# A change to a kernel

A Trainium2 kernel in raw Bass. Each change is traced through the code before it is run; then its result is given, and at the end why.

## The inputs

From the reference program:

~~~python
D_MODEL = 1024
BATCH = 1
SEQ = 512
DEPTH = 1
DEC_BATCH = 8
DEC_SEQ = 8
PAST_LEN = 4096
PAGE_SIZE = 128
N_META = 16
D_LRU = 1024
LRU_BLOCKS = 16
LRU_BW = D_LRU // LRU_BLOCKS
LRU_CONV = 4
LRU_C = 8.0
ML_HEADS = 4
D_ML = 1024
ML_DH = D_ML // ML_HEADS
MLSTM_CHUNK = 64
D_FF = 2816
FFN_CONV = 3
N_IN = D_LRU + 4 * D_ML + 2 * ML_HEADS + 2 * D_MODEL
EPS = 1e-6
kernel_name = "hawk_mlstm_parallel_gated_convffn_step"
~~~

The reference program's inputs, by name, type and shape:

~~~text
x_prompt: float32 [1, 512, 1024]
x_sample: float32 [8, 8, 1024]
state_lru_conv: float32 [1, 8, 3, 1024]
state_lru_h: float32 [1, 8, 1024]
state_mlstm_C: float32 [1, 8, 4, 256, 256]
state_mlstm_n: float32 [1, 8, 4, 256]
state_mlstm_m: float32 [1, 8, 4]
state_ffn_conv: float32 [1, 8, 2, 5632]
meta_tokens: float32 [16, 1024]
norm1_g: float32 [1, 1024]
w_in: float32 [1, 1024, 7176]
b_in: float32 [1, 7176]
lru_conv_w: float32 [1, 4, 1024]
lru_conv_b: float32 [1, 1024]
lru_w_r: float32 [1, 16, 64, 64]
lru_b_r: float32 [1, 1024]
lru_w_i: float32 [1, 16, 64, 64]
lru_b_i: float32 [1, 1024]
lru_lambda: float32 [1, 1024]
mlstm_head_g: float32 [1, 1024]
w_branch_a: float32 [1, 1024, 1024]
w_branch_b: float32 [1, 1024, 1024]
w_out: float32 [1, 1024, 1024]
norm2_g: float32 [1, 1024]
w_up: float32 [1, 1024, 5632]
ffn_conv_w: float32 [1, 3, 5632]
ffn_conv_b: float32 [1, 5632]
w_down: float32 [1, 2816, 1024]
final_g: float32 [1024]
~~~

## The kernel

This version passes the check below. Parts that the changes do not touch are left out, as marked.

~~~python
import numpy as np
import concourse.bass as bass
from concourse import mybir
from contextlib import ExitStack
F32 = mybir.dt.float32
F32R = mybir.dt.float32r
ALU = mybir.AluOpType
ACT = mybir.ActivationFunctionType
AX = mybir.AxisListType
ds = bass.ds
D = 1024
P = 128
KT = D // P
SEQ, META = 512, 16
TP = SEQ + META
NB, LS = 8, 8
T = TP + NB * LS
# ... lines 18 to 21 left out
TT = -(-T // P)
# ... lines 23 to 41 left out
C_N1, C_N2, C_BIN, C_BGA, C_BGB, C_CW, C_CB, C_BR, C_BI = 0, 8, 16, 56, 64, 72, 104, 112, 120
# ... lines 43 to 47 left out
NROW = 15
# ... lines 49 to 66 left out
SPLIT = 2 * P
GATE_W = 32 + HEADS
def job(n):
    f, part = n % 8, n // 8
    return (f, 0, SPLIT) if part == 0 else (f, SPLIT, T)
PARTS = (1, 2, 0, 3)
TILES, T_NEXT = {}, T_HEAD0
for h_ in range(-1, HEADS):
# ... lines 75 to 78 left out
    elif h_ + 1 < HEADS:
# ... lines 80 to 104 left out
TW = TT * P
# ... lines 106 to 119 left out
TB = 4 * T
# ... lines 121 to 140 left out
class Chain:
# ... lines 142 to 152 left out
    def loop(self, first, last, per, body):
        start = self.n
        with self.eng.Fori(first, last) as i:
# ... lines 156 to 158 left out
            assert self.n == per, (self.n, per)
# ... lines 160 to 169 left out
def hybrid_layer(nc, a, o):
    w_in, b_in = a["w_in"][0], a["b_in"][0]
    ctx = ExitStack()
    with ctx:
        base = 16512
        def sb(name, shape, off, dt=F32):
            return nc.alloc_sbuf_tensor_at(name, shape, dt, offset=base + off)
        def sem(name):
            return ctx.enter_context(nc.semaphore(name))
        o_a = 6 * SLOT
        o_c = o_a + 16 * TB
        o_b = o_c + 8 * TB
        o_h = o_b + 8 * TB
        o_p = o_h + 85568
        stage = sb("stage", [P, 2, HK * P], 0)
        whi = sb("whi", [P, 2, HK * P], 2 * SLOT, F32R)
        wlo = sb("wlo", [P, 2, HK * P], 4 * SLOT, F32R)
        ulast = stage[:, 0, D:D + 8 * 27].rearrange("p (f n) -> p f n", n=27)
        hlast = stage[:, 0, D + 224:D + 224 + 72].rearrange("p (b f) -> p b f", f=8)
        xh = sb("xh", [P, 8, T], o_a, F32R)
        xl = sb("xl", [P, 8, T], o_a + 8 * TB, F32R)
        merged = sb("merged", [P, 8, T], o_c)
        hb = sb("hb", [P, 8, T], o_b)
        gs = sb("gate_scratch", [HEADS, 6, T], o_b)
        sq_tok = [sb(f"sq_tok{j}", [P, D], o_b + 4 * D * j) for j in range(2)]
# ... lines 195 to 201 stand in the diff
        assert 4 * D * TT + TB <= SB
        def head_slot(name, shape, off):
            return [sb(f"{name}{s}", shape, o_h + SB * s + off) for s in range(2)]
        q = head_slot("q", [P, 2, T], 0)
        k = head_slot("k", [P, 2, TW], 2 * TB)
        so = head_slot("sig_o", [P, 2, T], 2 * TB + 8 * TW)
        kt = head_slot("k_tok", [P, TT, DH], 4 * TB + 8 * TW)
        vt = head_slot("v_tok", [P, TT, VW], 4 * TB + 8 * TW + 5120)
        r = o_h + 2 * SB
        rows = sb("rows", [P, NROW, P], r)
        u = sb("u", [P, 8, UW], o_h + SB)
        hh = sb("hh", [P, 8, T], o_h + SB, F32R)
        bd = [sb("lru_w_r", [P, 8, P], o_h + SB + 32 * UW), sb("lru_w_i", [P, 8, P], o_p + 512 * NROW + 1024)]
        uc = sb("uc", [P, 8, UN], r)
        hl = sb("hl", [P, 8, UN], r, F32R)
        rg = sb("lru_r", [P, UN], r + 32 * UN)
        ig_ = [sb("lru_i0", [P, UN], r + 36 * UN), sb("lru_i1", [P, UN], r + 32320)]
        th = [sb("lru_tanh0", [P, UN], o_b + 6 * TB), sb("lru_tanh1", [P, UN], r + 40 * UN)]
        us = [sb("uc_swapped0", [P, UN], o_h + 2 * TB + 8 * TW), sb("uc_swapped1", [P, UN], o_h)]
# ... lines 221 to 225 left out
        cs = sb("c_sample", [P, 4, 2, DH], r + 2 * TB)
        cp0 = sb("c_prompt0", [P, 2, VW], r + 2 * TB + 8192)
        e1 = r + 2 * TB + 10272
        wt1 = sb("w_t1", [P, TW], e1 + TB)
        nt = sb("num_tok", [P, TT, VW], e1 + TB + 4 * TW)
        assert 2 * TB + 10272 + TB + 4 * TW + 4 * TT * VW <= 25152
# ... lines 232 to 234 left out
        assert 32320 + TB + 2 * SB <= 85568
        late = sb("c_late", [P, 2, 2, DH], o_h + 8 * TB)
# ... lines 237 to 252 left out
        ml = sb("ml", [P, 8, T], o_h + SB + 8 * TB, F32R)
        xsq = sb("x_sq", [P, 2, T], o_c)
        rbc = sb("rstd", [P, T], o_c + 2 * TB)
        fout = sb("f_out", [18 * FC_SET, FC, P], o_c + 3 * TB)
        gh = sb("gh", [P, HK, TD], o_h, F32R)
        gl = sb("gl", [P, HK, TD], o_h + HK * TB, F32R)
        r = o_h + 2 * HK * TB
# ... lines 260 to 263 left out
        pr = sb("product", [P, TD], o_c + 3 * TB + 8 * D)
        whi3 = sb("whi_third", [P, HK * P], o_p - 2 * SLOT, F32R)
        wlo3 = sb("wlo_third", [P, HK * P], o_p - SLOT, F32R)
        assert r + 72 * UPT <= o_p - 2 * SLOT
# ... lines 268 to 277 left out
        assert 16 * TW + 4 * TT * D <= 16 * TB
        fsq = [sb("fin_sum", [P, TW], o_a), sb("fin_sq0", [P, TW], o_a + 4 * TW), sb("fin_sq1", [P, TW], o_a + 8 * TW)]
        facc, f7 = fsq[0], sb("fin_last", [P, TW], o_a + 12 * TW)
        cols = sb("cols", [P, NROW * P], o_p)
        r = o_p + 512 * NROW
        ident = sb("ident", [P, P], r)
# ... lines 284 to 305 left out
        ring = ctx.enter_context(nc.psum_tensor("ring", [P, 2, 2, 512], F32))
        bank = ctx.enter_context(nc.psum_tensor("bank", [P, 4, 512], F32))
        wide = [ring[:, s].rearrange("p h t -> p (h t)") for s in range(2)]
        def X(n):
            return bank[:, n % 2, 272:272 + P]
        def Y(n):
            return bank[:, n % 2, 0:VW]
        def NU(n):
            return bank[:, n % 2, 400:432]
        ZP = bank[:, 2:4, 0:VW]
        by = bank[:, 2]
        def bank2(s):
            return bank[:, 2 * s:2 * s + 2].rearrange("p h t -> p (h t)")
        def of(z, t0=0, t1=T):
            return z[:, BEGIN + t0:BEGIN + t1]
        def of_first(z, t0=0, t1=T):
            return z[:, SPLIT + t0:SPLIT + t1]
        def ring_bank(n):
            return ring[:, n % 4 // 2, n % 2]
        def halves(m0):
            return (m0, HALF), (HALF, T)
        def turned(name, h):
            if h:
                return wide[TILES[name, h] % 2]
            return bank2(1 if name == "ltok" else 0)
        def ffn_out(n):
# ... lines 332 to 339 stand in the diff
        tile_done, tile_evicted = sem("tile_done"), sem("tile_evicted")
        x_in = [sem(f"x_in{i}") for i in range(TT)]
        rows_in = [sem("rows_in0"), sem("rows_in1")]
        gate_rows_in, x2_in = sem("gate_in"), sem("x2_in")
        const_done, xn_hi = sem("const_done"), sem("xn_hi")
        n1_in, gate_w_in, raw_done, diag_done, rb_psum, rb_ready, xn_lo, xn_lo_b, x_spill = (
            sem("n1_in"), sem("gate_w_in"), sem("raw_done"), sem("diag_done"), sem("rb_psum"), sem("rb_ready"),
            sem("xn_lo"), sem("xn_lo_b"), sem("x_spill"))
        rms_done, x_sq = sem("rms_done"), sem("x_sq")
        lam_abs, lam_exp, gate_abs, gate_exp, gates_ready = (
            sem("lam_abs"), sem("lam_exp"), sem("gate_abs"), sem("gate_exp"), sem("gates_ready"))
        us_in = [sem("us_in0"), sem("us_in1")]
        bd_in, negc_ready = sem("bd_in"), sem("negc_ready")
        bd_zero, conv_done, lru_ps, lru_sig, lru_exp, lru_q, lru_sq, lru_h, lru_hi, lru_lo_ = (
            sem("bd_zero"), sem("conv_done"), sem("lru_ps"), sem("lru_sig"), sem("lru_exp"), sem("lru_q"),
            sem("lru_sq"), sem("lru_h"), sem("lru_hi"), sem("lru_lo"))
        lc_done, lc_ready = sem("lc_done"), sem("lc_ready")
        c_in = [sem(f"c_in{n}") for n in range(C_SLOTS)]
        c_out = [sem(f"c_out{n}") for n in range(C_SLOTS)]
# ... lines 359 to 381 left out
        fin_sq, fin_acc, fin_gain, fin_first, fin_last, fin_sum, fin_root, fin_rms, fin_turned = (
            sem("fin_sq"), sem("fin_acc"), sem("fin_gain"), sem("fin_first"), sem("fin_last"), sem("fin_sum"),
            sem("fin_root"), sem("fin_rms"), sem("fin_turned"))
# ... lines 385 to 393 left out
        def _(sp):
# ... lines 395 to 409 left out
            def load_tile(dst, sems, i):
# ... lines 411 to 413 left out
                elif i < TT - 1:
# ... lines 415 to 456 left out
            def main_load(g):
# ... lines 458 to 462 left out
                elif g < 24:
# ... lines 464 to 611 left out
            for i in range(TT):
# ... lines 613 to 616 left out
                elif i < TT - 1:
# ... lines 618 to 625 left out
        def _(pool):
            st = Chain(pool, pool_step)
            st(pool.memset(ident[:, :], 0.0))
# ... lines 629 to 632 left out
            st.link(pool.affine_select(out=ident[:, :], in_=ident[:, :], compare_op=ALU.not_equal, fill=1.0, base=0,
# ... lines 634 to 643 left out
                c0 = 2 * PAIR * (b // 2) + PAIR + LS * (b % 2)
                m = mask[:, 1, c0:c0 + LS]
                st.link(pool.affine_select(out=m, in_=m, compare_op=ALU.is_ge, fill=NEG, base=-c0,
                                      pattern=[[0, LS]], channel_multiplier=1))
            for j in range(1, 4):
                st(pool.memset(mask[:, 1, 2 * PAIR * j:2 * PAIR * j + PAIR], NEG))
            st.wait()
            for j in range(1, 4):
                st(pool.memset(mask[2 * PAIR * j:2 * PAIR * j + PAIR, 1, :], NEG))
            st.wait()
            def lo(b, slot, n):
                pool.wait_ge(w_hi, b + 1)
                pool.tensor_tensor(wlo[:, slot, 0:n], stage[:, slot, 0:n], whi[:, slot, 0:n].bitcast(F32),
                                   ALU.subtract).then_inc(w_lo, 1)
            def los(b0, n, size):
                with pool.Fori(0, n // 2) as i:
                    for j in range(2):
                        lo(b0 + 2 * i + j, (b0 + j) % 2, size)
# ... lines 662 to 668 stand in the diff
            pool.wait_ge(w_hi, 1)
            pool.tensor_tensor(gate_columns(glo), gate_in_w.rearrange("p k (g h) -> p k g h", h=HEADS),
                               gate_columns(ghi).bitcast(F32), ALU.subtract).then_inc(w_lo, 1)
            for n in range(2, 8):
                xn_low(n)
            pool.wait_ge(w_lo, 2)
            lo(2, 0, D)
            los(3, B_WA + 5, D)
            pool.wait_ge(lru_h, 8)
            pool.wait_ge(lru_ps, 8)
            st(pool.memset(vt[0][:, :, DH:VW], 1.0))
            st(pool.memset(vt[1][:, :, DH:VW], 1.0))
            st(pool.memset(q[0][:, :, 0:M0], 0.0))
            st.wait()
            pool.memset(qz[:, :, :, :], 0.0).then_inc(qz_zero, 1)
            los(B_WA + 8, B_WB - B_WA - 8, D)
            lo(B_WB, B_WB % 2, D)
            pool.wait_ge(w_lo, B_WB + 2)
            los(B_WB + 2, B_FFN - B_WB - 2, D)
            for i in range(2 * B_HALF):
# ... lines 689 to 691 left out
                pool.tensor_tensor(l_[:, 0:n], stage[:, b % 2, 0:n], w_[:, 0:n].bitcast(F32), ALU.subtract
                                   ).then_inc(w_lo, 1)
        @block.scalar
        def _(act):
            st = Chain(act, act_step)
            def hi(b, slot, n, t, loaded):
# ... lines 698 to 700 left out
                act.activation(whi[:, slot, 0:n], stage[:, slot, 0:n], ACT.Copy).then_inc(w_hi, 1)
# ... lines 702 to 724 left out
                if i:
                    st.wait()
                st(act.activation(sq_tok[0][0:n, :], x_tok[0:n, i], ACT.Square, accum_out=ss[0:n, i:i + 1]))
                st.wait()
            def rms_of(i):
                n = P if i < TT - 1 else LAST
                if i % 2:
                    act.wait_ge(x_sq, i // 2 + 1)
                act.activation(rms[0:n, i:i + 1], ss[0:n, i:i + 1], ACT.Sqrt, scale=1.0 / D,
                               bias=eps[0:n]).then_inc(rms_done, 1)
            def raw_copy(n):
                f, t0, t1 = job(n)
                act.wait_ge(tile_done, T_XN + n + 1)
                act.activation(x_raw[:, f, t0:t1], ring_bank(n)[:, 0:t1 - t0], ACT.Copy).then_inc(raw_done, 1)
            def row_copy(part):
                t0, t1 = (0, SPLIT) if part == 0 else (SPLIT, T)
                act.wait_ge(rb_psum, part + 1)
                act.activation(rrow[:, t0:t1], bank[:, 3 - part, 0:t1 - t0], ACT.Copy).then_inc(rb_ready, 1)
# ... lines 743 to 749 stand in the diff
                    ins = act.activation(cols[:, P * m:P * m + ROWS[m]],
                                         wide[t % 2][:, P * (m - m0):P * (m - m0) + ROWS[m]], ACT.Copy)
                    if m < m1 - 1:
                        st(ins)
                    else:
                        ins.then_inc(tile_evicted, 1)
            square_tile(0)
            rms_of(0)
            act.wait_ge(tile_done, T_COLS + 1)
            act.activation(cols[:, C_N1:C_N1 + 8], ring_bank(3)[:, 0:8], ACT.Copy).then_inc(tile_evicted, 1)
            for n in range(4):
                raw_copy(n)
            rms_of(1)
            row_copy(0)
            square_tile(2)
            rms_of(2)
            for n in range(2):
                xn_high(n)
# ... lines 768 to 770 left out
            act.activation(gate_columns(ghi), gate_in_w.rearrange("p k (g h) -> p k g h", h=HEADS), ACT.Copy
# ... lines 772 to 800 left out
            st(act.activation(gs[:, 0, :], of_first(bank2(0))[0:HEADS], ACT.Identity, bias=gbias[:, 0:1]))
            act.wait_ge(tile_evicted, t)
            act.activation(gs[:, 1, :], of_first(bank2(0))[32:32 + HEADS], ACT.Copy).then_inc(tile_evicted, 1)
# ... lines 804 to 807 left out
            def lru_sigmoids(p):
# ... lines 809 to 815 left out
                st(act.activation(hu(rg[:, :]), bank[:, 0:2, 0:UH], ACT.Sigmoid, bias=cols[:, C_BR + p:C_BR + p + 1]))
                act.activation(hu(ig_[p % 2][:, :]), bank[:, 2:4, 0:UH], ACT.Sigmoid, bias=cols[:, C_BI + p:C_BI + p + 1]
# ... lines 818 to 825 left out
            def lru_split(p):
                act.wait_ge(lru_h, p + 1)
                st(act.activation(hh[:, p, 0:TP], uc[:, p, 0:TP], ACT.Copy))
                act.activation(hh[:, p, TP:T].rearrange("p (b l) -> p b l", l=LS),
                               uc_samples(p), ACT.Copy
# ... lines 831 to 847 left out
            def evict_u(g):
                t = T_U + g
                z = bank2(1)[:, SPLIT - BEGIN:] if g == 0 else wide[t % 2]
                bias = cols[:, C_BIN + g:C_BIN + g + 1]
# ... lines 852 to 863 left out
            def project(n):
# ... lines 865 to 867 left out
                if h == HEADS:
# ... lines 869 to 871 left out
                    evict(t, gbs[:, jj, M0:], of(z, M0), ACT.Sigmoid, bias=cols[:, C_BGB + jj:C_BGB + jj + 1])
                    return
                dst = (q[s], k[s], vf, so[s])[part]
                bias = cols[:, C_BIN + 8 * (part + 1) + 2 * h + j:][:, 0:1]
# ... lines 876 to 884 left out
                elif part == 0:
# ... lines 886 to 888 left out
            def k_tokens(h):
                t, s = TILES["ktok", h], h % 2
                evict(t, kt[s][:, 0:4].rearrange("p c d -> p (c d)"), turned("ktok", h)[:, 0:4 * DH], ACT.Copy)
            def v_tokens(h):
# ... lines 893 to 895 left out
                if h:
                    evict(TILES["vtok", h], dst, src, ACT.Copy)
                    act.wait_ge(tile_done, t + 1)
                else:
                    act.wait_ge(tile_done, t + 1)
                    st(act.activation(dst, src, ACT.Copy))
                st(act.activation(kt[s][:, 4], z[:, 0:DH], ACT.Copy))
                evict(t, vt[s][:, 4, 0:DH], z[:, DH:2 * DH], ACT.Copy)
# ... lines 904 to 912 left out
            for g in range(31):
# ... lines 914 to 919 left out
                elif g < 16:
# ... lines 921 to 923 left out
                    evict(t, merged[:, f, M0:], of(wide[t % 2], M0), ACT.Sigmoid, bias=cols[:, C_BGA + f:C_BGA + f + 1])
                elif g < 24:
# ... lines 926 to 928 left out
                    elif g == 22:
                        v_tokens(0)
                elif g == 24:
                    act.wait_ge(lc_done, 1)
                    st(act.activation(conv_out[:, :], bank2(0)[0:27, :], ACT.Copy))
                    act.activation(h_out[:, :], bank2(1)[0:72, 0:P], ACT.Copy).then_inc(lc_ready, 1)
            act.wait_ge(gt_done, 1)
            act.activation(guard, bank[:, 3, 0:4 * TT], ACT.Exp, scale=-1.0).then_inc(guard_ready, 1)
# ... lines 937 to 945 left out
            def hb_split(f):
                act.activation(xh[:, f, M0:], hb[:, f, M0:], ACT.Copy).then_inc(hb_hi, 1)
# ... lines 948 to 950 left out
            for h in range(HEADS):
                for n in range(8):
# ... lines 953 to 962 left out
                    if h + 1 < HEADS:
# ... lines 964 to 966 left out
                        elif n == 4:
# ... lines 968 to 973 left out
            def wb_pair(i):
                for j in range(2):
# ... lines 976 to 980 left out
                    act.activation(flat(mh[:, ds(f, 1), M0:]), flat(merged[:, ds(f, 1), M0:]), ACT.Copy).then_inc(m_hi, 1)
            wb_pair(0)
            act.wait_ge(n_turned, 1)
            act.activation(n_rows[:, :], by[0:72, 0:P], ACT.Copy).then_inc(n_ready, 1)
# ... lines 985 to 987 left out
            def ffn_hi(i):
# ... lines 989 to 992 left out
                act.activation(ffn_weight(i)[0][:, 0:n], stage[:, b % 2, 0:n], ACT.Copy).then_inc(w_hi, 1)
            def out_pair(i, final=False):
                for j in range(2):
                    b, t, f = B_OUT + 2 * i + j, T_OUT + 2 * i + j, 2 * i + j
                    if final and j:
# ... lines 998 to 1004 left out
                    act.activation(flat(xh[:, ds(f, 1), M0:]), flat(resid[:, ds(f, 1), M0:]), ACT.Copy,
                                   scale=cols[:, ds(f + C_N2, 1)]).then_inc(x2_hi, 1)
# ... lines 1007 to 1009 left out
            out_pair(3, final=True)
            def rms_root():
                act.wait_ge(ssum_done, 1)
                act.activation(rbc[:, M0:], of(bank2(0), M0), ACT.Sqrt, scale=1.0 / D, bias=eps).then_inc(frms, 1)
            rms_root()
            ffn_hi(2)
            for h in range(2):
# ... lines 1017 to 1020 left out
                def product_hi(k_):
                    act.wait_ge(prod_done, HK * h + k_ + 1)
                    act.activation(gh[:, k_], pr[:, :], ACT.Copy).then_inc(g_hi, 1)
# ... lines 1024 to 1037 left out
                else:
                    def square(m):
# ... lines 1040 to 1042 left out
                        act.activation((facc if m == 0 else fsq[1 + m % 2])[:, META:T], resid[:, m, META:], ACT.Square
                                       ).then_inc(fin_sq, 1)
                        act.wait_ge(fin_sq, m + 1)
                        act.activation(resid[:, m, META:], resid[:, m, META:], ACT.Copy,
                                       scale=cols[:, C_FG + m:C_FG + m + 1]).then_inc(fin_gain, 1)
# ... lines 1048 to 1055 left out
                    st(act.activation(flat(fout[:, 0:full]), bank2(0)[0:18 * FC_SET, 0:P * full], ACT.Copy))
                    st.wait()
                    act.activation(fout[0:rest, full], bank2(0)[0:rest, P * full:P * full + P], ACT.Copy
# ... lines 1059 to 1067 left out
            def last_square(n):
                t0, t1 = halves(META)[n]
                act.wait_ge(fin_first, n + 1)
                act.activation(fsq[2][:, t0:t1], resid[:, 7, t0:t1], ACT.Square).then_inc(fin_sq, 1)
            def root(n):
                i0, i1 = (0, 2) if n == 0 else (2, TT)
                act.wait_ge(fin_sum, n + 1)
                act.activation(rmsf[:, i0:i1], fsum[n], ACT.Sqrt, scale=1.0 / D, bias=eps).then_inc(fin_root, 1)
            def scale(i):
                n = P if i < TT - 1 else LAST
                act.wait_ge(fin_rms, 1 if i < 2 else 2)
                act.wait_ge(fin_turned, i + 1)
                act.activation(y[0:n, i, 0:512], final[i][0:n, 0:512], ACT.Copy, scale=rmsf[0:n, i:i + 1]
# ... lines 1081 to 1090 left out
        def _(dve):
            st = Chain(dve, dve_step)
            stt, ts, tt, cpy = dve.scalar_tensor_tensor, dve.tensor_scalar, dve.tensor_tensor, dve.tensor_copy
            def mul_add(out, in0, scalar, in1, op0=ALU.mult, op1=ALU.add):
                return stt(out=out, in0=in0, scalar=scalar, in1=in1, op0=op0, op1=op1)
            def square_tile(i, count):
                n = P if i < TT - 1 else LAST
                dve.wait_ge(x_in[i], 16 if i < TT - 1 else 32)
                dve.wait_ge(const_done, 2)
                if count:
                    dve.wait_ge(x_sq, count)
                stt(out=sq_tok[1][0:n, :], in0=x_tok[0:n, i], scalar=1.0, in1=x_tok[0:n, i], op0=ALU.mult,
                    op1=ALU.mult, accum_out=ss[0:n, i:i + 1]).then_inc(x_sq, 1)
            def rms_diag(i, roots):
                n = P if i < TT - 1 else LAST
                dve.wait_ge(rms_done, roots)
                st.link(dve.reciprocal(rms[0:n, i:i + 1], rms[0:n, i:i + 1]))
                ts(diag[i][0:n, 0:n], ident[0:n, 0:n], rms[0:n, i:i + 1], None, ALU.mult).then_inc(diag_done, 1)
            def xn_scaled(n):
# ... lines 1110 to 1125 stand in the diff
            dve.wait_ge(const_done, 2)
            rms_diag(0, 1)
            square_tile(1, 0)
            rms_diag(1, 2)
            dve.wait_ge(tile_evicted, T_XN)
            for n in range(4):
                xn_scaled(n)
            square_tile(3, 1)
            rms_diag(2, 3)
            rms_diag(3, 5)
            rms_diag(4, 5)
            for n in range(4, 8):
                xn_scaled(n)
            dve.wait_ge(w_hi, 2)
            dve.wait_ge(w_lo, 1)
            tt(wlo[:, 1, 0:D], stage[:, 1, 0:D], whi[:, 1, 0:D].bitcast(F32), ALU.subtract).then_inc(w_lo, 1)
            xn_scaled(8)
            xn_scaled(9)
# ... lines 1144 to 1159 left out
            def log1p_terms(z2, p, m0, m1):
                for m in range(m0, m1, -1):
                    st.link(mul_add(p, p, 1.0 / (2 * m + 1), z2, ALU.add, ALU.mult))
            def log1p_rest(y, z, z2, p, m0=LSE_TERMS - 1):
                log1p_terms(z2, p, m0, 0)
                st.link(mul_add(p, p, 1.0, z, ALU.add, ALU.mult))
                st.link(ts(z, p, 2.0, None, ALU.mult))
            dve.wait_ge(tile_evicted, T_COLS2 + 1)
            st(ts(qb, cols[:, C_BIN + 8:C_BIN + 16], 1.0 / 16, None, ALU.mult))
            for g in range(2):
                hist = cols[:, C_LC[g]:C_LC[g] + 96].rearrange("p (b l f) -> p f b l", l=LW - 1, f=8)
# ... lines 1171 to 1173 left out
            def lru_rates():
                L_ = cols[:, C_LAM:C_LAM + 8]
                mul_add(lam[0], L_, -1.0, L_, ALU.mult, ALU.max).then_inc(lam_abs, 1)
# ... lines 1177 to 1182 left out
                st(cpy(nst[:, 1:NS, :], cols[:, C_NS:C_NS + 64].rearrange("p (b n) -> p b n", n=8)))
            def conv(f):
# ... lines 1185 to 1187 left out
                w = [cols[:, C_CW + 8 * m + f:C_CW + 8 * m + f + 1] for m in range(LW)]
                st(cpy(ulast[:, f, :].rearrange("p (n l) -> p n l", l=LW - 1),
                       u[:, f, US - UGR:UW].rearrange("p (n l) -> p n l", l=UGR)[:, :, LS:]))
                st.link(ts(uc[:, f], u[:, f, 0:UN], w[0], cols[:, C_CB + f:C_CB + f + 1], ALU.mult, ALU.add))
                for m in range(1, LW - 1):
                    st.link(mul_add(uc[:, f], u[:, f, m:m + UN], w[m], uc[:, f]))
                mul_add(uc[:, f], u[:, f, LW - 1:UW], w[LW - 1], uc[:, f]).then_inc(conv_done, 1)
# ... lines 1195 to 1199 left out
            def lru_square(p):
# ... lines 1201 to 1207 left out
                mul_add(t_[:, :], rg[:, :], 1.0, t_[:, :], ALU.add, ALU.mult).then_inc(lru_q, 1)
            def lru_scan(p):
# ... lines 1210 to 1212 left out
                st(cpy(before(i_), cols[:, C_H0:C_H0 + 64].rearrange("p (b f) -> p b f", f=8)[:, :, p]))
# ... lines 1214 to 1219 left out
            def lru_lo(p):
                dve.wait_ge(lru_hi, p + 1)
                st.wait()
                x, rest = uc[:, p], cols[:, C_LC[0]:C_LC[0] + NB * LS]
                st(tt(hl[:, p, 0:TP], x[:, 0:TP], hh[:, p, 0:TP].bitcast(F32), ALU.subtract))
                st.wait()
                st.link(tt(rest.rearrange("p (b l) -> p b l", l=LS),
                           uc_samples(p), hh[:, p, TP:T].bitcast(F32).rearrange("p (b l) -> p b l", l=LS),
                           ALU.subtract))
                cpy(hl[:, p, TP:T], rest).then_inc(lru_lo_, 1)
            ig, f_, yy, s3, s4, s5 = (gs[:, m, :] for m in range(6))
            def gates_abs():
                dve.wait_ge(tile_evicted, T_GATE + 1)
                st.link(ts(f_, f_, gbias[:, 1:2], None, ALU.add))
                mul_add(yy, f_, -1.0, f_, ALU.mult, ALU.max).then_inc(gate_abs, 1)
# ... lines 1235 to 1237 left out
            def gates_log():
                log1p_rest(yy, s3, s4, s5, LSE_MID)
                st.link(ts(yy, f_, 0.0, None, ALU.min))
                st.link(tt(f_, yy, s3, ALU.subtract))
# ... lines 1242 to 1253 left out
            def gates_rows():
                A, M, Bc = yy, s4, s3
                st(dve.memset(gq[0:96 + HEADS, TP + PAIR:TW], 0.0))
                st.link(tt(A, Bc, M, ALU.subtract))
# ... lines 1258 to 1260 left out
                st(tt(gq[32:32 + HEADS, 0:N0], ig[:, 0:N0], Bc[:, 0:N0], ALU.subtract))
                st(tt(late_pairs(gq[32:32 + HEADS, N0:TW]), grouped(ig[:, N0:T], PAIR), grouped(Bc[:, N0:T], PAIR),
                      ALU.subtract))
# ... lines 1264 to 1291 left out
            for g in range(3, 24):
# ... lines 1293 to 1305 left out
                elif g == 20:
                    gates_log_first()
                elif g == 22:
                    log1p_terms(s4, s5, LSE_TERMS - 1, LSE_MID)
                elif g == 23:
# ... lines 1311 to 1339 left out
            def hb_rest(f):
                dve.wait_ge(hb_hi, f + 1)
                tt(xl[:, f, M0:], hb[:, f, M0:], xh[:, f, M0:].bitcast(F32), ALU.subtract).then_inc(hb_lo, 1)
            for h in range(HEADS):
# ... lines 1344 to 1368 left out
                for c in range(TT):
# ... lines 1370 to 1381 left out
                    def update_prompt():
# ... lines 1383 to 1388 left out
                        mul_add(cpr[:, :, :], cpr[:, :, :], ebc[:, last_:last_ + 1], ZP).then_inc(z_evicted, 1)
                    def update_sample(idx):
                        dve.wait_ge(z_done, kap + idx + 2)
                        C, col = state(h, idx).rearrange("p i v -> p (i v)"), TP + LS * ORDER[idx] + LS - 1
                        mul_add(C, C, ebc[:, col:col + 1], bank[:, idx % 4]).then_inc(z_evicted, 1)
# ... lines 1394 to 1424 left out
                    st.link(mul_add(ng, den, -1.0, den, ALU.mult, ALU.max))
                    st.link(mul_add(ng, guard[:, h:4 * TT:4], D_MAX, ng, ALU.min, ALU.max))
                    st.link(mul_add(ng, ng, EPS, ng, ALU.mult, ALU.mult))
                    dve.wait_ge(sq_done, n + 1)
                    mul_add(rtok, nss, 1.0 / DH, ng, ALU.mult, ALU.add).then_inc(var_done, 1)
# ... lines 1430 to 1440 left out
                    for j in range(2):
                        f = 2 * h + j
                        gcol = cols[:, C_HG + f:C_HG + f + 1]
# ... lines 1444 to 1446 left out
                        st(mul_add(hb[:, f, M0:N0], bank2(j)[:, M0:N0], gcol, so[s][:, j, M0:N0], ALU.mult, ALU.mult))
                        st.wait()
                        mul_add(grouped(hb[:, f, N0:T], PAIR), late_pairs(bank2(j)[:, N0:TW]), gcol,
# ... lines 1450 to 1455 left out
            tt(wlo[:, b % 2, 0:D], stage[:, b % 2, 0:D], whi[:, b % 2, 0:D].bitcast(F32), ALU.subtract).then_inc(w_lo, 1)
            def wb_pair(i):
                for j in range(2):
# ... lines 1459 to 1466 left out
                    tt(flat(ml[:, ds(f, 1), M0:]), flat(m_), flat(mh[:, ds(f, 1), M0:]).bitcast(F32), ALU.subtract
# ... lines 1468 to 1475 left out
            def out_pair(i):
                for j in range(2):
# ... lines 1478 to 1482 left out
                    mul_add(flat(xl[:, ds(f, 1), M0:]), flat(r_), cols[:, ds(f + C_N2, 1)],
                            flat(xh[:, ds(f, 1), M0:]).bitcast(F32), ALU.mult, ALU.subtract).then_inc(x2_lo, 1)
# ... lines 1485 to 1494 left out
            def accumulate(m):
                dve.wait_ge(fin_sq, m + 1)
                if m > 1:
                    dve.wait_ge(fin_acc, m - 1)
                tt(facc[:, META:T], facc[:, META:T], fsq[1 + m % 2][:, META:T], ALU.add).then_inc(fin_acc, 1)
            hist = cols[:, C_FC:C_FC + P * NB].rearrange("p (b c) -> p b c", c=P)
            for h in range(2):
# ... lines 1502 to 1514 left out
                def conv(k_, j):
                    ft = k_ + HK * h + UPT // 2 * j
                    U, c_ = up[:, j], cv[:, j, 0:CV_N]
                    w = [cols[:, C_FCW[m] + ft:C_FCW[m] + ft + 1] for m in range(FW)]
                    bias = cols[:, C_FCB + ft:C_FCB + ft + 1]
                    st.link(ts(c_, U[:, 0:CV_N], w[0], bias, ALU.mult, ALU.add))
                    st.link(mul_add(c_, U[:, 1:1 + CV_N], w[1], c_))
                    ins = mul_add(c_, U[:, 2:2 + CV_N], w[2], c_)
# ... lines 1523 to 1534 left out
                def product_lo(k_):
                    dve.wait_ge(g_hi, HK * h + k_ + 1)
                    tt(gl[:, k_], pr[:, :], gh[:, k_].bitcast(F32), ALU.subtract).then_inc(g_lo, 1)
# ... lines 1538 to 1552 left out
                for m in range(8):
# ... lines 1554 to 1558 left out
                    if h and m == 0:
                        for b_ in (facc, fsq[2], f7):
# ... lines 1561 to 1566 left out
            def last_add(n):
                t0, t1 = halves(META)[n]
# ... lines 1569 to 1572 left out
                tt(resid[:, 7, t0:t1], of(z, t0, t1), resid[:, 7, t0:t1], ALU.add).then_inc(fin_first, 1)
                dve.wait_ge(fin_first, n + 1)
                ts(f7[:, t0:t1], resid[:, 7, t0:t1], cols[:, C_FG + 7:C_FG + 8], None, ALU.mult).then_inc(fin_last, 1)
            def inverse(n):
                i0, i1 = (0, 2) if n == 0 else (2, TT)
                dve.wait_ge(fin_root, n + 1)
                dve.reciprocal(rmsf[:, i0:i1], rmsf[:, i0:i1]).then_inc(fin_rms, 1)
            def scale(i):
                n = P if i < TT - 1 else LAST
                dve.wait_ge(fin_rms, 1 if i < 2 else 2)
                dve.wait_ge(fin_turned, i + 1)
                ts(y[0:n, i, 512:], final[i][0:n, 512:], rmsf[0:n, i:i + 1], None, ALU.mult).then_inc(y_dve, 1)
            last_add(0)
            dve.wait_ge(fin_sq, 8)
            dve.wait_ge(fin_acc, 6)
            tt(facc[:, META:CUT], facc[:, META:CUT], fsq[2][:, META:CUT], ALU.add).then_inc(fin_acc, 1)
# ... lines 1589 to 1596 left out
        def _(pe):
            def begin(t):
                if not isinstance(t, int) or t >= 2:
                    pe.wait_ge(tile_evicted, t - 1)
            def split_product(z, slot, kn, xh_, xl_, wait_k=None, ks=None, weight=None, m0=0):
                wh, wl = weight or (whi[:, slot], wlo[:, slot])
                for kk in ks or range(kn):
                    if wait_k:
                        wait_k(kk)
                    for m, (w, x) in enumerate(((wh, xh_), (wh, xl_), (wl, xh_))):
                        for t0, t1 in halves(m0):
                            last = pe.matmul(of(z, t0, t1), w[:, kk * P:kk * P + P], x[:, kk, t0:t1],
                                             start=kk == 0 and m == 0, stop=kk == kn - 1 and m == 2)
                return last
            def gemm(b, t, bslot, tslot, kn, xh_, xl_, wait_k=None, m0=M0, free=None):
                pe.wait_ge(w_lo, b + 1)
                if free is None:
                    begin(t)
                else:
                    pe.wait_ge(tile_evicted, free)
                split_product(wide[tslot], bslot, kn, xh_, xl_, wait_k, m0=m0).then_inc(tile_done, 1)
# ... lines 1618 to 1623 stand in the diff
                                        rows[0:ROWS[m], m, :], ident[0:ROWS[m], 0:ROWS[m]])
                last.then_inc(tile_done, 1)
            def turn(n, tiles):
                f, t0, t1 = job(n)
                for i in tiles:
                    m = P if i < TT - 1 else LAST
                    pe.wait_ge(x_in[i], 32 if i in (0, TT - 1) else 16)
                    last = pe.transpose(ring_bank(n)[:, P * i - t0:P * i - t0 + m], x_tok[0:m, i, P * f:P * f + P],
                                        ident[0:m, 0:m])
                return last
            def part_step(z, M, wh, wl, kk, part):
                f, t0, t1 = job(8 * part + kk)
                pe.wait_ge(xn_lo_b if part else xn_lo, kk + 1)
                for m, (w, x) in enumerate(((wh, xh), (wh, xl), (wl, xh))):
                    last = pe.matmul(of_first(z, t0, t1)[0:M], w[:, M * kk:M * kk + M], x[:, f, t0:t1],
                                     start=kk == 0 and m == 0, stop=kk == KT - 1 and m == 2)
                return last
            def gate_step(part, kk):
                pe.wait_ge(w_lo, 1)
                return part_step(bank2(0), GATE_W, ghi, glo, kk, part)
            def first_step(part, kk):
                pe.wait_ge(w_lo, 2)
                pe.wait_ge(rb_ready, 2)
# ... lines 1647 to 1652 stand in the diff
                turn(n, [1]).then_inc(tile_done, 1)
            def rms_rows(part):
# ... lines 1655 to 1665 stand in the diff
            def late_turn(n):
# ... lines 1667 to 1672 stand in the diff
            late_turn(9)
            gate_step(0, 1)
            late_turn(10)
            late_turn(11)
            gate_step(0, 2)
            gate_step(0, 3)
            gate_step(0, 4)
            late_turn(12)
            gate_step(0, 5)
            late_turn(13)
            gate_step(0, 6)
            gate_step(0, 7)
            gate_step(1, 0)
            late_turn(14)
            first_step(0, 0)
            first_step(0, 1)
            gate_step(1, 1)
            late_turn(15)
# ... lines 1691 to 1706 left out
            def lru_gates(p):
# ... lines 1708 to 1713 left out
                if p == 0:
                    for g in range(2):
                        for hf in range(2):
                            last = pe.matmul(bank[:, 2 * g + hf, 0:UH], bd[g][:, p, :], uc[:, p, UH * hf:UH * hf + UH],
# ... lines 1718 to 1722 left out
                for hf in range(2):
                    c_ = slice(UH * hf, UH * hf + UH)
                    for g, k_, m_ in ((0, A, A), (0, B, B), (1, A, B), (1, B, A)):
                        x_ = us[p % 2][k_, c_] if g else uc[k_, p, c_]
                        last = pe.matmul(bank[m_, 2 * g + hf, 0:UH], bd[g][k_, p, m_], x_, start=True, stop=True,
                                         tile_position=(k_.start, m_.start), skip_group_check=True)
                last.then_inc(lru_ps, 1)
            for g in range(1, 16):
                if g in LRU_TURN:
                    lru_gates(LRU_TURN.index(g))
                gemm(B_U + g, T_U + g, (B_U + g) % 2, (T_U + g) % 2, KT, xh, xl, m0=0 if g < 8 else M0,
                     free=T_COLS2 + 1 if g == 1 else None)
            def fill(h, n, ks=range(KT)):
# ... lines 1736 to 1743 left out
                last = split_product(wide[proj_slot(h, n)], b % 2, KT, xh, xl, ks=ks, m0=m0)
# ... lines 1745 to 1749 left out
            def tokens(z, src, chunks, at=0):
                for c in chunks:
                    for jj in range(2):
                        last = pe.transpose(z[:, at + DH * (c - chunks[0]) + P * jj:][:, 0:P],
                                            chunk(src, jj, c), ident[:, :])
# ... lines 1755 to 1773 left out
            for n in range(8):
# ... lines 1775 to 1779 left out
                elif n == 6:
                    v_tokens(0)
            for f in range(8):
                t = T_WA + f
                gemm(B_WA + f, t, (B_WA + f) % 2, t % 2, KT, hh, hl, None if f else lambda kk: pe.wait_ge(lru_lo_, kk + 1))
                if f == 0:
                    pe.wait_ge(tile_evicted, TILES["ltok", 0] + 1)
                    for m in range(8):
                        pe.transpose(bank2(0)[0:27, P * m:P * m + P], ulast[:, m, :], ident[:, :])
                    pe.transpose(bank2(1)[0:72, 0:P], stage[:, 0, D + 224:D + 224 + 72], ident[:, :]).then_inc(lc_done, 1)
                elif f == 6:
                    pe.wait_ge(gates_ready, 1)
                    pe.wait_ge(lc_ready, 1)
                    for b_, r0 in ((2, 32), (3, 96)):
                        for c in range(TT):
                            last = pe.transpose(bank[:, b_, 4 * c:4 * c + HEADS], gq[r0:r0 + HEADS, P * c:P * c + P],
                                                ident[r0:r0 + HEADS, r0:r0 + HEADS])
# ... lines 1797 to 1800 left out
            for h in range(HEADS):
# ... lines 1802 to 1816 left out
                def values(c):
# ... lines 1818 to 1822 left out
                    def across(t0, M, done):
                        pe.wait_ge(qe_done, 6 * h + 6)
                        pe.wait_ge(z_evicted, kap)
                        for ii in range(2):
                            last = pe.matmul(Y(n)[0:M], qe[:, ii, t0:t0 + M], cp[s][:, ii, :], start=False,
                                             stop=done and ii == 1, skip_group_check=True)
                        return last
                    def outer():
# ... lines 1831 to 1834 left out
                        elif h:
# ... lines 1836 to 1867 left out
                    def outers(g):
                        kappa = NKW * h + TT + g
                        pe.wait_ge(kw_done, kappa + 1)
                        for ii in range(2):
                            for j in range(4):
                                rows_ = slice(32 * j, 32 * j + 32)
                                lz = pe.matmul(bank[:, j, DH * ii:DH * ii + DH], kw[kappa % 3][rows_, P * ii:P * ii + P],
# ... lines 1875 to 1887 left out
                    def turn_back(j):
                        pe.wait_ge(nt_scaled, TT * (h + 1))
                        pe.wait_ge(z_evicted, kap + 7 + 2 * j)
                        for i in range(TT):
                            last = pe.transpose(bank2(j)[:, P * i:P * i + P], nt[:, i, P * j:P * j + P], ident[:, :])
# ... lines 1893 to 1901 left out
                for c in range(TT):
# ... lines 1903 to 1906 left out
                    if h + 1 < HEADS:
                        if c == 1:
                            k_tokens(h + 1)
                        elif c == 3:
                            v_tokens(h + 1)
            for f in range(2):
                gemm(B_WB + f, T_WB + f, (B_WB + f) % 2, (T_WB + f) % 2, KT, xh, xl,
# ... lines 1914 to 1916 left out
            pe.transpose(by[0:72, 0:P], nst[:, :, :].rearrange("p b n -> p (b n)"), ident[:, :]).then_inc(n_turned, 1)
            for f in range(2, 8):
                t = T_WB + f
                gemm(B_WB + f, t, (B_WB + f) % 2, t % 2, KT, xh, xl)
# ... lines 1921 to 1925 left out
            def x2_arrived(kk):
                pe.wait_ge(x2_lo, kk + 1)
                if kk == 6:
                    pe.wait_ge(sq_sum, 1)
                    for t0, t1 in halves(M0):
                        last = pe.matmul(of(bank2(0), t0, t1), ones[:, :], rbc[:, t0:t1],
                                         start=True, stop=True)
                    last.then_inc(ssum_done, 1)
            def ffn_begin(n):
# ... lines 1935 to 1938 left out
                elif ffn_bank(n) < 2:
# ... lines 1940 to 1942 left out
            def ffn_steps(n, kn, xh_, xl_, ks, wait_k=None, m0=M0, at=0):
                w, l, z = *ffn_weight(n), ffn_out(n)
                for kk in ks:
                    if wait_k:
                        wait_k(kk)
                    for m, (w_, x_) in enumerate(((w, xh_), (w, xl_), (l, xh_))):
                        for t0, t1 in halves(m0):
                            last = pe.matmul(of(z, t0, t1), w_[:, kk * P:kk * P + P], x_[:, kk, t0 - at:t1 - at],
                                             start=kk == 0 and m == 0, stop=kk == kn - 1 and m == 2)
                return last
            for h in range(2):
                n0 = B_HALF * h
                for idx in range(2 * HK):
                    ffn_begin(n0 + idx)
                    ffn_steps(n0 + idx, KT, xh, xl, range(KT), x2_arrived if n0 + idx == 0 else None
# ... lines 1958 to 1968 left out
                for m in range(2, 7 if h else 8):
                    ffn_begin(d0 + m)
                    down_steps(m, range(HK)).then_inc(tile_done, 1)
                    if h and m == 2:
                        pe.wait_ge(tile_evicted, T_FFN + d0 + 1)
                        for n in range(FC):
                            ft, w_ = FC_SET * n, 18 * min(FC_SET, UPT - FC_SET * n)
                            last = pe.transpose(bank2(0)[0:w_, P * n:P * n + P],
                                                flast[:, ft:ft + w_ // 18].rearrange("p f r -> p (f r)"), ident[:, :])
                        last.then_inc(fc_done, 1)
            def sums(buf, tiles, start=True, stop=True):
                for i in tiles:
                    z = fsum[0][:, i:i + 1] if i < 2 else fsum[1][:, i - 2:i - 1]
                    last = pe.matmul(z, buf[:, P * i:P * i + P], ones[:, 0:1], start=start and i in (0, 2), stop=stop,
                                     skip_group_check=True)
                return last
            def turns(i, fs):
                n = P if i < TT - 1 else LAST
                for f in fs:
                    x_ = f7[:, P * i:P * i + n] if f == 7 else resid[:, f, P * i:P * i + n]
                    last = pe.transpose(final[i][0:n, P * f:P * f + P], x_, ident[:, :])
                return last
            def half_steps(part, ks):
                n = 2 * B_HALF - 1
                w, l, z = *ffn_weight(n), ffn_out(n)
                t0, t1 = halves(META)[part]
                for kk in ks:
                    for m, (w_, x_) in enumerate(((w, gh), (w, gl), (l, gh))):
                        last = pe.matmul(of(z, t0, t1), w_[:, kk * P:kk * P + P], x_[:, kk, t0 - META:t1 - META],
                                         start=kk == 0 and m == 0, stop=kk == HK - 1 and m == 2)
                return last
            ffn_begin(2 * B_HALF - 1)
            half_steps(0, range(HK)).then_inc(fin_half, 1)
            half_steps(1, range(3))
            pe.wait_ge(fin_gain, 7)
            pe.wait_ge(fc_evicted, 1)
            turns(0, range(7))
            turns(1, range(7))
            pe.wait_ge(tile_evicted, ffn_tile(1, 2 * HK + 6) + 1)
            pe.wait_ge(fin_acc, 7)
            sums(facc, range(2)).then_inc(fin_sum, 1)
            pe.wait_ge(fin_last, 1)
            turns(0, [7]).then_inc(fin_turned, 1)
# ... lines 2012 to 2028 stand in the diff
        "w_out", "norm2_g", "w_up", "ffn_conv_w", "ffn_conv_b", "w_down", "final_g"]
_OUTS = [("y_prompt", (1, SEQ, D)), ("y_sample", (NB, LS, D)),
         ("p_lru_conv", (1, 1, 3, D)), ("p_lru_h", (1, 1, D)), ("p_mlstm_C", (1, 1, HEADS, DH, DH)),
         ("p_mlstm_n", (1, 1, HEADS, DH)), ("p_mlstm_m", (1, 1, HEADS)), ("p_ffn_conv", (1, 1, 2, 2 * FF)),
         ("s_lru_conv", (1, NB, 3, D)), ("s_lru_h", (1, NB, D)), ("s_mlstm_C", (1, NB, HEADS, DH, DH)),
         ("s_mlstm_n", (1, NB, HEADS, DH)), ("s_mlstm_m", (1, NB, HEADS)), ("s_ffn_conv", (1, NB, 2, 2 * FF))]
def kernel(**inputs):
    import concourse.bacc as bacc
    from concourse.bass_utils import run_bass_kernel_spmd
    nc = bacc.Bacc("TRN2", target_bir_lowering=False, num_devices=1)
    arrays, a, o = {}, {}, {}
    for name in _INS:
        x = np.ascontiguousarray(inputs[name])
        arrays[f"in_{name}"] = x
        a[name] = nc.dram_tensor(f"in_{name}", x.shape, mybir.dt.from_np(x.dtype), kind="ExternalInput").ap()
    for name, shape in _OUTS:
        o[name] = nc.dram_tensor(f"out_{name}", shape, F32, kind="ExternalOutput").ap()
    hybrid_layer(nc, a, o)
    r = run_bass_kernel_spmd(nc, [arrays], core_ids=[0])
    return tuple(r.results[0][f"out_{name}"] for name, _ in _OUTS)
~~~

## The check

Each version is built for the chip and then run in the instruction-level simulator with its race detector on. The run must end, and the outputs must be finite and agree with the reference within bounds. A version can fail by a data race, a semaphore race, a deadlock, NaN or inf, wrong values, a read of memory that it has not written, or a refusal by the build. The simulator fills memory that was never written with NaN and refuses most reads of bytes that still belong to an earlier tile.

## Change 1, to the kernel above

~~~diff
--- before.py
+++ after.py
@@ -195,7 +195,8 @@
         resid = sb("resid", [P, 8, T], o_b)
         x_raw = sb("x_raw", [P, 8, T], o_c)
         diag = [sb(f"rms_diag{i}", [P, P], o_b + 8 * D + 512 * i) for i in range(TT)]
-        xn_full = [sb(f"xn_full{i}", [P, T - SPLIT], o_b + 8 * D + 512 * TT + 4 * (T - SPLIT) * i) for i in range(4)]
+        xn_full = [sb(f"xn_full{i}", [P, T - SPLIT], o_b + 8 * D + 512 * TT + 4 * (T - SPLIT) * i) for i in range(6)]
+        assert 8 * D + 512 * TT + 24 * (T - SPLIT) <= 8 * TB
         x_tok = sb("x_tok", [P, TT, D], o_h)
         rrow = sb("rms_row", [P, T], o_h + 4 * D * TT)
         SB = 6 * TB + 10272 + 384
@@ -332,8 +333,8 @@
             s = ffn_bank(n)
             return wide[(T_FFN + s) % 2] if s < 2 else bank2(s - 2)
         late_ring = [wide[(T_FFN + m) % 2] for m in range(2)]
-        final = [bank2(0), bank2(1), late_ring[1], late_ring[0], bank2(0)]
-        fsum = late_ring[0][:, 0:2], late_ring[0][:, 512:512 + TT - 2]
+        final = [bank2(0), bank2(1), late_ring[0], late_ring[1], bank2(0)]
+        fsum = late_ring[1][:, 0:2], late_ring[1][:, 4:4 + TT - 2]
         CUT = 2 * P
         w_loaded = [sem("w_loaded0"), sem("w_loaded1")]
         w_hi, w_lo = sem("w_hi"), sem("w_lo")
@@ -662,7 +663,7 @@
             def xn_low(n):
                 f, t0, t1 = job(n)
                 pool.wait_ge(xn_hi, n + 1)
-                pool.tensor_tensor(xl[:, f, t0:t1], xn_full[n % 4][:, 0:t1 - t0], xh[:, f, t0:t1].bitcast(F32),
+                pool.tensor_tensor(xl[:, f, t0:t1], xn_full[n % 6][:, 0:t1 - t0], xh[:, f, t0:t1].bitcast(F32),
                                    ALU.subtract).then_inc(xn_lo, 1)
             xn_low(0)
             xn_low(1)
@@ -743,7 +744,7 @@
             def xn_high(n):
                 f, t0, t1 = job(n)
                 act.wait_ge(tile_evicted, T_XN + n + 1)
-                act.activation(xh[:, f, t0:t1], xn_full[n % 4][:, 0:t1 - t0], ACT.Copy).then_inc(xn_hi, 1)
+                act.activation(xh[:, f, t0:t1], xn_full[n % 6][:, 0:t1 - t0], ACT.Copy).then_inc(xn_hi, 1)
             def columns(t, m0, m1):
                 act.wait_ge(tile_done, t + 1)
                 for m in range(m0, m1):
@@ -1110,16 +1111,16 @@
                 f, t0, t1 = job(n)
                 dve.wait_ge(rb_ready, n // 8 + 1)
                 dve.wait_ge(raw_done, n + 1)
-                if 4 <= n < 12:
-                    dve.wait_ge(xn_lo, n - 3)
-                elif n >= 12:
-                    dve.wait_ge(xn_lo_b, n - 11)
-                mul_add(xn_full[n % 4][:, 0:t1 - t0], ring_bank(n)[:, 0:t1 - t0], cols[:, C_N1 + f:C_N1 + f + 1],
+                if 6 <= n < 14:
+                    dve.wait_ge(xn_lo, n - 5)
+                elif n >= 14:
+                    dve.wait_ge(xn_lo_b, n - 13)
+                mul_add(xn_full[n % 6][:, 0:t1 - t0], ring_bank(n)[:, 0:t1 - t0], cols[:, C_N1 + f:C_N1 + f + 1],
                         rrow[:, t0:t1], ALU.mult, ALU.mult).then_inc(tile_evicted, 1)
             def xn_low(n):
                 f, t0, t1 = job(n)
                 dve.wait_ge(xn_hi, n + 1)
-                tt(xl[:, f, t0:t1], xn_full[n % 4][:, 0:t1 - t0], xh[:, f, t0:t1].bitcast(F32), ALU.subtract
+                tt(xl[:, f, t0:t1], xn_full[n % 6][:, 0:t1 - t0], xh[:, f, t0:t1].bitcast(F32), ALU.subtract
                    ).then_inc(xn_lo_b, 1)
             st.link(dve.memset(bd[0][:, :, :], 0.0))
             dve.memset(bd[1][:, :, :], 0.0).then_inc(bd_zero, 1)
@@ -1618,6 +1619,10 @@
             pe.wait_ge(const_done, 2)
             pe.wait_ge(n1_in, 16)
             pe.transpose(ring_bank(3)[:, 0:8], rows[0:8, 0, :], ident[0:8, 0:8]).then_inc(tile_done, 1)
+            def keep_clock(count):
+                for _ in range(count):
+                    pe.transpose(bank[:, 0, 0:P], ident[:, :], ident[:, :])
+            keep_clock(10)
             def row_transposes(t, m0, m1):
                 for m in range(m0, m1):
                     last = pe.transpose(wide[t % 2][:, P * (m - m0):P * (m - m0) + ROWS[m]],
@@ -1647,6 +1652,7 @@
                 return part_step(bank2(1), P, whi[:, 1], wlo[:, 1], kk, part)
             for n in range(4):
                 if n == 3:
+                    keep_clock(4)
                     pe.wait_ge(tile_evicted, T_COLS + 1)
                 turn(n, [0])
             for n in range(4):
@@ -1655,11 +1661,14 @@
                 tiles = range(2) if part == 0 else range(2, TT)
                 for i in tiles:
                     m = P if i < TT - 1 else LAST
+                    if i == 1:
+                        keep_clock(5)
                     pe.wait_ge(diag_done, i + 1)
                     last = pe.matmul(bank[:, 3 - part, P * (i - tiles[0]):P * (i - tiles[0]) + m], ones[0:m, :],
                                      diag[i][0:m, 0:m], start=i == tiles[0], stop=True, skip_group_check=True)
                 last.then_inc(rb_psum, 1)
             rms_rows(0)
+            keep_clock(6)
             def next_turn(n, tiles):
                 pe.wait_ge(tile_evicted, T_XN + n - 3)
                 turn(n, tiles).then_inc(tile_done, 1)
@@ -1667,6 +1676,7 @@
                 next_turn(n, range(2, TT))
             for n in range(4, 8):
                 next_turn(n, range(2))
+            keep_clock(10)
             gate_step(0, 0)
             rms_rows(1)
             late_turn(8)
@@ -2012,17 +2022,18 @@
             turns(1, [7]).then_inc(fin_turned, 1)
             half_steps(1, range(3, HK)).then_inc(tile_done, 1)
             sums(facc, range(2, TT), stop=False)
+            turns(2, range(5))
+            pe.wait_ge(fin_sq, 9)
+            sums(fsq[2], range(2, TT), start=False).then_inc(fin_sum, 1)
+            turns(2, range(5, 7))
+            pe.wait_ge(fin_first, 2)
+            pe.wait_ge(fin_last, 2)
+            turns(2, [7]).then_inc(fin_turned, 1)
+            pe.wait_ge(fin_root, 2)
+            turns(3, range(8)).then_inc(fin_turned, 1)
             pe.wait_ge(y_act, 1)
             pe.wait_ge(y_dve, 1)
-            turns(4, range(7))
-            pe.wait_ge(fin_sq, 9)
-            sums(fsq[2], range(2, TT), start=False).then_inc(fin_sum, 1)
-            pe.wait_ge(fin_first, 2)
-            pe.wait_ge(fin_last, 2)
-            turns(2, range(8)).then_inc(fin_turned, 1)
-            pe.wait_ge(fin_root, 2)
-            turns(3, range(8)).then_inc(fin_turned, 1)
-            turns(4, [7]).then_inc(fin_turned, 1)
+            turns(4, range(8)).then_inc(fin_turned, 1)
 _INS = ["x_prompt", "x_sample", "state_lru_conv", "state_lru_h", "state_mlstm_C", "state_mlstm_n",
         "state_mlstm_m", "state_ffn_conv", "meta_tokens", "norm1_g", "w_in", "b_in", "lru_conv_w", "lru_conv_b",
         "lru_w_r", "lru_b_r", "lru_w_i", "lru_b_i", "lru_lambda", "mlstm_head_g", "w_branch_a", "w_branch_b",
~~~

### Trace

1. The hunks, in order.
 - `xn_full` goes from 4 to 6 slots of 336 fp32, with an assert on the `o_b` region.
 - `final[2]` and `final[3]` swap ring halves. `fsum` moves from `late_ring[0]` columns 0:2 and 512:515 to `late_ring[1]` columns 0:2 and 4:7.
 - Pool `xn_low`, ACT `xn_high` and DVE `xn_scaled`/`xn_low` index by `n % 6`, and the waits on `xn_lo`/`xn_lo_b` shift.
 - `keep_clock(count)` adds PE transposes of `ident` into `bank[:, 0, 0:128]`, at five call sites.
 - The tail of the PE stream is reordered: `turns(2)` starts early, and all of `turns(4)` goes last behind `y_act` and `y_dve`.

2. Space. T = 528 + 64 = 592, TT = 5, TB = 2368. The sum is 8192 + 2560 + 24·336 = 8192 + 2560 + 8064 = 18816, against 8·2368 = 18944, so 128 bytes remain. New slots 4 and 5 lie at 16128..17472 and 17472..18816 of `o_b`. `x_tok` begins at `o_h` = `o_b` + 18944 and is not touched.

3. Later tenants of those bytes. `th[0]` sits at 6·TB = 14208 and may reach slot 4; `hb` and `resid` cover the region too. Could a tenant write while a slot is still read? The LRU work needs projection tiles. The gate and first tiles go through `part_step`, which waits `xn_lo_b if part else xn_lo` to `kk + 1` for each kk, hence 8 on each. Those counts come from the instructions that read the slots last, and each `xn_low(n)` waits `xn_hi` n+1, which covers the ACT read. The printed tenants are therefore ordered. Lines 221 to 225 are left out and cannot be judged.

4. Slot reuse. Job n overwrites job n−6. At n = 6 the wait is `xn_lo` ≥ 1, meaning job 0 is consumed; at n = 11 it is ≥ 6 (job 5); at n = 13 it is ≥ 8 (job 7). At n = 14 `xn_lo_b` ≥ 1 covers job 8, and n = 15 with ≥ 2 covers job 9. Pool performs jobs 0..7 and DVE jobs 8..15, matching the semaphores' owners. For n < 6 there is no earlier occupant.

5. Can the new waits hang DVE? Job 12 formerly needed DVE's own job 8 and now needs Pool's `xn_lo` ≥ 7. Job 11 already needed `xn_lo` ≥ 8, so Pool must have been able to finish by then. Jobs 14 and 15 formerly needed DVE jobs 10 and 11, and now need the earlier 8 and 9. Every requirement is weaker or already met at that place in the stream, so no cycle arises.

6. `keep_clock` operands. `ident` is fp32 [128,128] in SBUF, and the output is 128 fp32 columns of one bank. The first call follows `pe.wait_ge(const_done, 2)`, as does the neighbouring transpose that reads `ident`, so its bytes are written.

7. `keep_clock` bank. Which groups are open? `rms_rows(0)` has its group in bank 3, and the call at `i == 1` falls between the `start=True` matmul and the second one. The transposes can clear bits only in bank 0, so bank 3 survives. `rms_rows(1)` has i in 2..4 and never calls it, which matters because `gate_step(0, 0)` has by then opened a group in bank 0 at columns 256..512. The last call, `keep_clock(10)`, stands before `gate_step(0, 0)`, whose `start=True` clears the bits. The printed ACT readers at that time are `row_copy` on banks 3 and 2 and `raw_copy` on the ring. No printed access of another engine meets bank 0 then.

8. Where the last FFN tile z lives. `ffn_bank` is left out. Still, `turns(0, range(7))` and `turns(1, range(7))` fill `bank2(0)` and `bank2(1)` while z is partial, so z is in the ring. The former code wrote column 512 of `late_ring[0]` with no wait for the second half's reader, while its `turns(2)` into `late_ring[1]` waited `fin_first` 2. This places z in `late_ring[1]`, the half that now holds `fsum`.

9. Does `fsum` damage z? A matmul stays in one bank, so the two halves split at column 512: half 0 in the first bank, half 1 in the second. Half 0 begins at `BEGIN + 16` or later, beyond columns 0:2 and 4:7. The first `sums(facc, range(2))` follows `fin_acc` ≥ 7. Before that seventh increment DVE runs `last_add(0)` and its `fin_first` wait, so the half 0 read is over. `half_steps(1, ...)` accumulates in the second bank, whose bits are not cleared, since the Trainium skill's PSUM page gives `first_mm` only the bank holding the output. z is intact.

10. Sums sharing a bank. Columns 0 and 1 are finished when `sums(facc, range(2, TT), stop=False)` starts at i = 2. Its start clears bits, not data; columns 5 and 6 find clear bits and overwrite. `turns(2, range(5))` then writes `late_ring[0]`, other banks, so `sums(fsq[2], ..., start=False)` adds correctly.

11. Could the second `sums` collide with `root(0)`, which reads columns 0:2 on ACT? The same PSUM page states that different columns of one bank still collide if accessed at once. Between `fin_sum` 1 and the second sums, PE waits only `fin_last` 1, which comes from DVE's `last_add(0)`. No semaphore puts `root(0)` first. The byte ranges are disjoint. In time, PE still runs two groups of transposes and `half_steps(1, range(3, HK))`: with HK = 11 that is 8·3 = 24 matmuls of hundreds of columns, while `root(0)` is one two-column Sqrt released by `fin_sum` 1. Concurrency is thus unlikely though not excluded by a semaphore. ACT's tail order at 1081 to 1090 is left out. This remains the open risk.

12. Reordered tail. `turns(2, range(5))` into `late_ring[0]` follows the wait on `tile_evicted` for `ffn_tile(1, 2 * HK + 6) + 1`, and the `resid` columns follow `fin_gain` 7. Its f = 7 part waits `fin_first` 2 and `fin_last` 2. `turns(3)` overwrites z and `fsum` in `late_ring[1]`: `fin_first` 2 closes z's read and `fin_root` 2 closes both roots. `turns(4)` waits `y_act` 1 and `y_dve` 1, so both halves of `final[0]` are read first. `fin_turned` still rises in tile order 0..4.

13. Deadlock in the tail. `fin_sq` 9 needs `last_square(1)`, which needs `fin_first` 2 from the finished half 1, and `tile_done` is raised before it. PE no longer waits on `y_act` before `fin_sum` 2, so dependencies only loosen.

14. Weighing. Slots, written-bits, values and waits close. The riskiest new access is the second `sums` in the bank that `root(0)` reads: disjoint columns, held apart by the 24 matmuls of `half_steps(1, range(3, HK))` rather than by a semaphore. A detector ordering whole banks would report a data race there; one that goes by bytes or by simulated overlap would not. The forecast leans to a pass, with that bank conflict as the alternative.

Verdict before the run: it passes the check (chance of passing: 62 in 100).

### Result

The version failed with a data race.

~~~text
PsumBankConflict: PSUM bank conflict (core 0): PE WRITE(ring) and the earlier Activation READ(ring) both use PSUM bank 0, partitions 0-31, and nothing orders them: the earlier instruction is Activation instruction #512 and engine PE is only synchronized with Activation instructions through #511.
Prior Instruction I-2246 : ACT Activation wait:S[fin_sum]>=1 out=[dt.float32@misc_143_set+104:[[256, 128], [1, 2]]] in=[dt.float32@ring_set:[[2048, 128], [1, 2]], dt.float32@misc_143_set+16:[[256, 128], [1, 1]], 0.0009765625, 0] func=ActivationFunctionType.Sqrt  update:S[fin_root]++1
Current Instruction I-12651 :  PE Matmult out=[dt.float32@ring_set+4:[[2048, 128], [1, 1]]] in=[dt.float32@ones_139_set:[[128, 128], [1, 1]], dt.float32@fin_sum_133_set+256:[[640, 128], [1, 128]]] start_tensor_calc=True stop_tensor_calc=False tile_size=(128, 128) tile_position=(0, 0) 
~~~

## Trying a fix

Step 11 found it: the message's `ring_set` read of two columns is `root(0)`, Activation #512, and the PE write at `ring_set+4` is the i = 2 matmul of `sums(facc, range(2, TT), stop=False)`. PE is ordered only through #511; it needs a wait on `fin_root` 1.

~~~diff
--- before.py
+++ after.py
@@ -2022,4 +2022,5 @@
             turns(1, [7]).then_inc(fin_turned, 1)
             half_steps(1, range(3, HK)).then_inc(tile_done, 1)
+            pe.wait_ge(fin_root, 1)
             sums(facc, range(2, TT), stop=False)
             turns(2, range(5))
~~~

`root(0)` raises `fin_root` to 1 after its read, so both later `sums` calls follow it. Its input needs only `fin_sum` 1, sent earlier by PE, and the finished second half precedes the new wait, so a cycle is unlikely despite the left-out ACT tail. No space or count changes. `turns(3)` already waits for `fin_root` 2. The remaining risk is a fault later in the reordered tail, such as a reader of `late_ring[0]` or of `final[0]`. Chance of passing: 88 in 100.

The patched version passed the check.

The passing run confirms that ordering `root(0)` before the second group's first write removes the reported race and that the new wait does not deadlock; the patched version was not run on a chip. The patch cures the fault and keeps every part of the change. It gives up the freedom of PE to start `sums(facc, range(2, TT), stop=False)` before `root(0)` ends.

## Why change 1 failed

By the Trainium skill's PSUM page, two engines on one bank and quadrant need an order even at disjoint columns. Before the change, the second group lay in `late_ring[0][:, 512:512 + TT - 2]`, one 512-column bank away from columns 0:2. That separation was the protection.

On a chip, the page gives `PSUM_COLLISION` and mostly wrong read data if the two overlap in time. The 24 matmuls of `half_steps(1, range(3, HK))` make an overlap unlikely without excluding it; not run.

The trace in hindsight. Step 11 found the right bank, reader, rule and write. Step 14 is the false step: it let elapsed time stand in for an order, writing that the 24 matmuls hold the accesses apart, and forecast a pass on that, although step 11 had written "No semaphore puts `root(0)` first".

Step 11's statement about the one wait on `fin_last` is true, and it was enough to decide the case: DVE raises that semaphore in `last_add(0)`, and nothing printed there waits for ACT's root.

The later `sums(fsq[2], ..., start=False)` also follow `pe.wait_ge(fin_sq, 9)`; whether ACT issues `root(0)` before `last_square(1)` is left out. The wait of the patched version closes that pair too.

To carry over. When a change moves two PSUM results into one bank and quadrant, look for an order, by one semaphore or a chain of them, between every two accesses there by different engines, reads included. Disjoint columns and intervening matmuls do not order them.
